# A change to a kernel

A Trainium2 kernel in Tile. Each change is traced through the code before it is run; then its result is given, and at the end why.

## The inputs

From the reference program:

~~~python
D_MODEL = 1024
BATCH = 1
SEQ = 512
DEPTH = 2
N_A = DEPTH // 2
N_B = DEPTH - N_A
POOL_WINDOWS = (2, 4, 8, 16)
N_POOL_GROUPS = len(POOL_WINDOWS)
GROUP_CH = D_MODEL // N_POOL_GROUPS
HEAD_DIM = 64
N_Q_HEADS = D_MODEL // HEAD_DIM
N_KV_HEADS = 4
Q_PER_KV = N_Q_HEADS // N_KV_HEADS
WINDOW = 128
BLOCK = 128
ROPE_THETA = 10000.0
ATTN_SCALE = 1.0 / math.sqrt(HEAD_DIM)
NEG_INF = -1e30
D_FF = 2816
CONV_WIDTH = 3
RMS_EPS = 1e-6
N_MIXERS = 2
N_A_LAYERS = (DEPTH + 1) // 2
N_B_LAYERS = DEPTH // 2
NORM_EPS = 1e-5
D_FF_2 = 4 * D_MODEL
N_MOD = 6
S5_WIDTH = D_MODEL
S5_GROUP = 16
S5_GROUPS = S5_WIDTH // S5_GROUP
S5_STATE = 64
S5_CHUNK = 128
S5_DT_MIN = 0.001
S5_DT_MAX = 0.1
M2_D_INNER = 2 * D_MODEL
M2_HEADDIM = 64
M2_HEADS = M2_D_INNER // M2_HEADDIM
M2_GROUPS = 4
M2_HPG = M2_HEADS // M2_GROUPS
M2_STATE = 128
M2_CONV = 4
M2_CHUNK = 128
M2_CONV_DIM = M2_D_INNER + 2 * M2_GROUPS * M2_STATE
M2_IN_DIM = M2_D_INNER + M2_CONV_DIM + M2_HEADS
M2_DT_MIN = 0.001
def setup_inputs(seed=0):
    out = dict(first_inputs(seed))
    for name, value in second_inputs(seed + 1).items():
        if name != "x":
            out[name + "_2"] = value
    return out
def setup_inputs(seed=0):
    import zlib
    import numpy as np
    out = dict(_drawn_inputs(seed))
    spreads = {}
    factors = {'ffn_conv_b': 3.481,
     'norm_mix_g_2': 5.718,
     'norm_mlp_g_2': 3.869,
     's5_lambda_re_2': 64.0,
     's5_lambda_im_2': 64.0,
     's5_log_dt_2': 64.0,
     's5_b_re_2': 64.0,
     's5_b_im_2': 64.0,
     's5_c_re_2': 64.0,
     's5_c_im_2': 64.0,
     's5_b_glu_2': 8.0,
     'm2_conv_b_2': 43.194,
     'm2_d_2': 52.16,
     'm2_norm_g_2': 25.917}
    for name, (base, spread) in spreads.items():
        noise = np.random.default_rng([zlib.crc32(name.encode()), seed]).standard_normal(out[name].shape)
        drawn = base * np.exp(spread * noise) if base else spread * noise
        out[name] = jnp.asarray(drawn.astype(out[name].dtype))
    for name, factor in factors.items():
        out[name] = (out[name] * factor).astype(out[name].dtype)
    return out
~~~

## The kernel

This version passes the check below. Parts that the changes do not touch are left out, as marked.

~~~python
import math
from contextlib import ExitStack, contextmanager
import numpy as np
import concourse.bass as bass
import concourse.tile as tile
from concourse import mybir
from concourse._compat import with_exitstack
from concourse.masks import make_identity
F32 = mybir.dt.float32
F32R = mybir.dt.float32r
BF16 = mybir.dt.bfloat16
I32 = mybir.dt.int32
# ... lines 13 to 17 left out
P = 128
# ... lines 19 to 50 left out
def net_kernel(ctx: ExitStack, tc: tile.TileContext, I: dict, out: bass.AP, parts=ALL):
    nc = tc.nc
    V, A, G, T = nc.vector, nc.scalar, nc.gpsimd, nc.tensor
    cst = ctx.enter_context(tc.tile_pool(name="cst", bufs=1))
# ... lines 55 to 62 left out
    def nm(s):
        uid[0] += 1
        return f"{s}_{uid[0]}"
    def at(s="a", dt=F32):
        return ap.tile([P, S], dt, tag="a", name=nm(s))
    def tt(s="t", dt=F32):
        return tp.tile([P, S], dt, tag="t", name=nm(s))
# ... lines 70 to 75 left out
    ident = cst.tile([P, P], F32, name="ident")
    make_identity(nc, ident)
# ... lines 78 to 98 left out
    def load_vecs(tiles):
        rows = []
        for t0 in (P * t for t in tiles):
            t1 = min(t0 + P, nrow)
            rt = tt("rt")[:, :P]
            rows.append((t0, t1, rt))
            for name, n in VECS:
                o = voff[name]
                a, b = max(o, t0), min(o + n, t1)
                if a < b:
                    flat = I[name]
# ... lines 110 to 115 left out
        def turn():
            for t0, t1, rt in rows:
                pt = psmm()
                T.transpose(pt[:, :t1 - t0], rt[:t1 - t0, :], ident[:t1 - t0, :t1 - t0])
# ... lines 120 to 130 left out
    def load_x():
        with tc.tile_pool(name="xld", bufs=4) as xld:
            src = I["x"].rearrange("b (t p) d -> (b t) p d", p=P)
            xt = []
            for t in range(4):
                a = xld.tile([P, D], F32, tag="xld", name=nm("xld"))
                nc.sync.dma_start(a, src[t])
                xt.append(a)
            for k in range(KD):
                pt = psmm()
                for t in range(4):
                    T.transpose(pt[:, t * P:(t + 1) * P], xt[t][:, k * P:(k + 1) * P], ident)
                V.tensor_copy(xT[k], pt)
    def wchunk(src, perm=False, gain=None, small=False, later=None):
# ... lines 145 to 154 left out
        if gain is not None:
            for k in range(a):
                g = vc(gain[0], gain[1] + k)
                A.activation(r3(hi)[:, k], r3(st)[:, k], AF.Copy, scale=g)
# ... lines 159 to 164 left out
        def split_():
            A.activation(h_, s_, AF.Copy)
            V.tensor_tensor(l_, s_, f(h_), ALU.subtract)
        split_() if later is None else later.append(split_)
# ... lines 169 to 175 left out
    def mm3(ps, wh, wl, xh, xl, first, last):
        T.matmul(ps, wh, xh, start=first, stop=False)
        T.matmul(ps, wh, xl, start=False, stop=False)
        return T.matmul(ps, wl, xh, start=False, stop=last).ins
# ... lines 180 to 221 left out
    class Norm:
# ... lines 223 to 239 left out
        def rs(self, span, eps):
# ... lines 241 to 243 left out
            for j in range(nb):
                T.matmul(ps[:, j * P:(j + 1) * P], self.acc[:, a + j * P:a + (j + 1) * P], ones, start=True, stop=True)
# ... lines 246 to 248 left out
            dg = tt("dg")
            for j in range(nb):
                V.tensor_scalar(dg[:, j * P:(j + 1) * P], ident, sr[:, j:j + 1], None, ALU.mult)
            out = ps[:, 256:256 + (b - a)]
            for j in range(nb):
                T.matmul(out[:, j * P:(j + 1) * P], ones, dg[:, j * P:(j + 1) * P], start=True, stop=True)
            return out
    def split_to(hi, lo, src, span):
        ts = slice(*span)
        hi_ = A.activation(hi[:, ts], src, AF.Copy)
# ... lines 259 to 326 left out
    class PreScale(PreNorm):
# ... lines 328 to 337 left out
        def parts(self, span):
# ... lines 339 to 341 left out
            return (lambda k: A.activation(hi[k], xT[k][:, ts], AF.Copy, scale=g[k]),
                    lambda k: V.scalar_tensor_tensor(lo[k], xT[k][:, ts], g[k], f(hi[k]), ALU.mult, ALU.subtract))
        def run(self, span):
            if self.rs is None:
                self.rs = xp.tile([P, S], F32, tag="rsx", name=nm("rsx"))
            A.activation(self.rs[:, slice(*span)], self.norm.rs(span, self.eps), AF.Copy)
# ... lines 348 to 377 left out
    def vecmat(pool, W, ncb, col, done, perm=False, queue=nc.gpsimd):
        def total(parts, cb):
            ps = psn.tile([P, 512], F32, tag="n", name=nm("pn"))
            for j in range(3):
                for q in range(4):
                    T.matmul(ps[:, 4 * q + j:4 * q + j + 1], parts[j][:, q * P:(q + 1) * P], one16,
# ... lines 384 to 388 left out
        for cb in range(ncb):
# ... lines 390 to 408 left out
            for j in range(3):
                A.activation(pv[j], av, AF.Copy)
# ... lines 411 to 415 left out
    def ada_units(pool, i):
        if not cond_set:
            cond_set.append(True)
# ... lines 419 to 426 left out
        yield from vecmat(pool, I["ada_w_2"][i], 12, lambda k: cond[:, k:k + 1], done,
                          queue=nc.sync if i else nc.gpsimd)
        if i == 0 and s5_on:
            yield from vecmat(pool, I["s5_w_in_2"][0], 2, lambda k: md(0, 0, k),
                              lambda cb, sums: V.tensor_copy(s5c[:, 4 * cb:4 * cb + 4], sums), perm=True)
    def s5_tables(pool, dr):
# ... lines 433 to 436 left out
        yield from s5_powers(pool, dr, pr, pi, cr, ci, sg, far, near)
        yield
        vr, vi = (at("s5v").rearrange("p (t g) -> p t g", t=8) for _ in range(2))
        for s in range(8):
            A.activation(vr[:, s], pr[:, 7 - s], AF.Copy)
            A.activation(vi[:, s], pi[:, 7 - s], AF.Copy, scale=sg)
        mats = s5_mats(pool, dr, pr, pi, vr, vi, cr, ci, sg)
        next(mats)
        for n in range(8):
            yield from s5_phasors(dr, n, far, near)
# ... lines 447 to 450 left out
    def s5_powers(pool, dr, pr, pi, cr, ci, sg, far, near):
# ... lines 452 to 455 left out
        for src in (I["s5_lambda_re_2"], I["s5_lambda_im_2"]):
# ... lines 457 to 459 left out
            T.transpose(pp[:, :64], t.rearrange("g e p -> g (e p)"), ident[:64, :64])
            o = sm("lamT")
            V.tensor_copy(o, pp[:, :64])
            lam.append(o)
        lr, li = lam
        dt = sm("dt")
        nc.sync.dma_start(dt, I["s5_log_dt_2"].broadcast_to([P, 64]))
# ... lines 467 to 471 left out
        G.memset(sg[:64], -1.0)
        G.memset(sg[64:], 1.0)
# ... lines 474 to 482 left out
        A.activation(cm, th, AF.Sin, scale=0.5)
# ... lines 484 to 486 left out
        V.tensor_tensor(nr, er, cm, ALU.mult)
        V.tensor_tensor(ni, er, sn, ALU.mult)
        G.memset(pr[:, 0], 1.0)
        G.memset(pi[:, 0], 0.0)
        V.tensor_tensor(pr[:, 1], nr, er, ALU.add)
        V.tensor_copy(pi[:, 1], ni)
        V.scalar_tensor_tensor(nr, er, -1.0, nr, ALU.add, ALU.add)
        t1 = sm("t1")
        V.tensor_tensor(sc, lr, lr, ALU.mult)
        V.tensor_tensor(t1, li, li, ALU.mult)
        V.tensor_tensor(sc, sc, t1, ALU.add)
        V.reciprocal(sc, sc)
        V.tensor_tensor(cr, nr, lr, ALU.mult)
        V.tensor_tensor(t1, ni, li, ALU.mult)
        V.tensor_tensor(cr, cr, t1, ALU.add)
        V.tensor_tensor(cr, cr, sc, ALU.mult)
        V.tensor_tensor(ci, ni, lr, ALU.mult)
        V.tensor_tensor(t1, nr, li, ALU.mult)
        V.tensor_tensor(ci, ci, t1, ALU.subtract)
        V.tensor_tensor(ci, ci, sc, ALU.mult)
        V.tensor_scalar(ci, ci, sg, None, ALU.mult)
        def cmul(orr, oi, ar, ai, br, bi, tmp):
            V.tensor_tensor(orr, ar, br, ALU.mult)
            V.tensor_tensor(tmp, ai, bi, ALU.mult)
            V.tensor_tensor(orr, orr, tmp, ALU.subtract)
            V.tensor_tensor(oi, ar, bi, ALU.mult)
            V.tensor_tensor(tmp, ai, br, ALU.mult)
            V.tensor_tensor(oi, oi, tmp, ALU.add)
        yield
        for w in (1, 2, 4):
            o = slice(w + 1, 2 * w + 1)
            top = [a[:, w].unsqueeze(1).broadcast_to([P, w, 64]) for a in (pr, pi)]
            tmp = tt("cm")[:, :64 * w].rearrange("p (t g) -> p t g", t=w)
            cmul(pr[:, o], pi[:, o], pr[:, 1:w + 1], pi[:, 1:w + 1], *top, tmp)
            if w > 1:
                yield
        r8 = dr["r8"]
        V.tensor_scalar(r8, ea, 8.0, None, ALU.mult)
        exp_exact(r8, scr())
        yield
        er_, ei_ = sm("e1r"), sm("e1i")
        V.tensor_scalar(er_, cm, 1.0, None, ALU.add)
        V.tensor_scalar(ei_, sn, sg, None, ALU.mult)
        turn = er_, ei_
        free = iter([(sm("e2r"), sm("e2i")), (lr, li), (dt, th), (er, nr), (ni, sc), (er_, ei_), (cm, sn), (ea, t1)])
        def squared(z):
            o, t = next(free), tt("cm")[:, :64]
            V.tensor_tensor(o[0], z[0], z[0], ALU.mult)
            V.tensor_tensor(t, z[1], z[1], ALU.mult)
            V.tensor_tensor(o[0], o[0], t, ALU.subtract)
            V.scalar_tensor_tensor(o[1], z[0], 2.0, z[1], ALU.mult, ALU.mult)
            return o
        for _ in range(3):
            turn = squared(turn)
        yield
        for tab in (near, far):
            G.memset(tab[0][:, :, 0:1], 1.0)
            G.memset(tab[1][:, :, 0:1], 0.0)
            for w in (1, 2, 4):
                by = [a.unsqueeze(2).broadcast_to([P, 64, w]) for a in turn]
                tmp = tt("cm")[:, :64 * w].rearrange("p (g t) -> p g t", t=w)
                lo, up = slice(0, w), slice(w, 2 * w)
                cmul(tab[0][:, :, up], tab[1][:, :, up], tab[0][:, :, lo], tab[1][:, :, lo], *by, tmp)
                if tab is near or w < 4:
                    turn = squared(turn)
                yield
    def s5_phasors(dr, n, far, near):
        g8 = slice(8 * n, 8 * n + 8)
        wide = lambda t: t.rearrange("p (g a b) -> p g a b", g=8, a=8)
        fr, fi = (t[:, g8].unsqueeze(3).broadcast_to([P, 8, 8, 8]) for t in far)
        nr_, ni_ = (t[:, g8].unsqueeze(2).broadcast_to([P, 8, 8, 8]) for t in near)
        for i, (a, b, c, d, op) in enumerate(((fr, nr_, fi, ni_, ALU.subtract), (fr, ni_, fi, nr_, ALU.add))):
            o, t = tt("ph"), tt("ph")
            V.tensor_tensor(wide(o), a, b, ALU.mult)
            V.tensor_tensor(wide(t), c, d, ALU.mult)
            V.tensor_tensor(o, o, t, op)
            nc.gpsimd.dma_start(dr["tab"][n][:, 512 * i:512 * i + 512], o)
            yield
    def s5_mats(pool, dr, pr, pi, vr, vi, cr, ci, sg):
        zt = tt("s5z")[:, :P]
# ... lines 567 to 575 stand in the diff
        def load(gb):
            g8 = slice(8 * gb, 8 * gb + 8)
            bs = pool.tile([P, 2, 8, 16], F32, tag="bs", bufs=1, name=nm("bs"))
            for e, (u, v) in enumerate(((bre, bim), (bim, bre))):
                nc.gpsimd.dma_start(bs[:64, e], u[g8].rearrange("g p h -> p g h"))
                nc.gpsimd.dma_start(bs[64:, e], v[g8].rearrange("g p h -> p g h"))
            cs = pool.tile([P, 2, 2, 64], F32, tag="cs", bufs=1, name=nm("cs"))
            for e, (u, v) in enumerate(((cre, cim), (cim, cre))):
                nc.gpsimd.dma_start(cs[:, e, 0], u[g8].rearrange("g h p -> (g h) p"))
                nc.gpsimd.dma_start(cs[:, e, 1], v[g8].rearrange("g h p -> (g h) p"))
            return bs, cs
        nxt = load(0)
        yield
        for gb in range(8):
            g8 = slice(8 * gb, 8 * gb + 8)
            bs, cs = nxt
            pc = bgps[0]()
            for e in range(2):
                T.transpose(pc[:, e * P:(e + 1) * P], cs[:, e].rearrange("r a p -> r (a p)"), ident)
            cc = pool.tile([P, 2, 8, 16], F32, tag="cc", bufs=1, name=nm("cc"))
# ... lines 596 to 602 stand in the diff
            cib = ci[:, g8].unsqueeze(2).broadcast_to([P, 8, 16])
            V.tensor_tensor(b0, bs[:, 0], crb, ALU.mult)
            V.tensor_tensor(tb, bs[:, 1], cib, ALU.mult)
            V.tensor_tensor(b0, b0, tb, ALU.add)
            V.tensor_tensor(b1, bs[:, 1], crb, ALU.mult)
            V.tensor_tensor(tb, bs[:, 0], cib, ALU.mult)
            V.tensor_tensor(b1, b1, tb, ALU.subtract)
            if gb < 7:
                nxt = load(gb + 1)
            yield
            for hf in range(2):
                g4 = slice(8 * gb + 4 * hf, 8 * gb + 4 * hf + 4)
                o4 = slice(4 * hf, 4 * hf + 4)
                wide = lambda t: t.rearrange("p (g t h) -> p g t h", g=4, t=8)
                cp = pool.tile([P, 4, 9, 16], F32, tag="cp", bufs=2, name=nm("cp"))
                tp8 = lambda a: a.unsqueeze(2).broadcast_to([P, 4, 8, 16])
                pw = lambda a: a[:, :, g4].rearrange("p t g -> p g t").unsqueeze(3).broadcast_to([P, 4, 8, 16])
                t = wide(tt("ct"))
                A.activation(cp[:, :, 0], cc[:, 0, o4], AF.Copy)
                V.tensor_tensor(cp[:, :, 1:], tp8(cc[:, 0, o4]), pw(pr[:, 1:]), ALU.mult)
                V.tensor_tensor(t, tp8(cc[:, 1, o4]), pw(pi[:, 1:]), ALU.mult)
                V.tensor_tensor(cp[:, :, 1:], cp[:, :, 1:], t, ALU.add)
                yield
                vp, t = wide(at("vp")), wide(tt("ct"))
# ... lines 627 to 660 stand in the diff
            tz = pool.tile([P, 8, P], F32, tag="tz", bufs=2, name=nm("tz"))
            for s in range(8):
                j = (8 - s) * 16
                nc.gpsimd.dma_start(tz[16 * s:16 * s + 16], dr["kflat"][g8, :, j:j + P].rearrange("g h j -> h g j"))
            yield
            th = pool.tile([P, 8, P], F32, tag="th", bufs=1, name=nm("th"))
            A.activation(th.rearrange("p g (h t) -> p g t h", h=16), tz.rearrange("p g (t h) -> p g t h", t=8), AF.Copy)
            nc.scalar.dma_start(dr["tab"][n][:, 3072:], th.rearrange("p g j -> p (g j)"))
            yield
    class Layer:
        def __init__(self, pre, load, head, body, tail, chain):
            self.pre, self.load, self.head, self.body, self.tail, self.chain = pre, load, head, body, tail, chain
    def seam(before, after):
        nxt = Norm()
        pre = after.pre(nxt)
        for hf in range(2):
            before.tail(hf, nxt)
            with tc.high_priority(offset=1500):
                before.chain(HALVES[hf], nxt, pre)
                if not pre.late:
                    pre.run(HALVES[hf])
        with tc.high_priority(offset=1500):
            if pre.late:
                pre.run(HALVES[0])
                pre.run(HALVES[1])
        after.load()
        after.head(0, pre)
        after.head(1, pre)
    no_bg = lambda n: None
    bg = [no_bg]
    bgps = [psmm]
    def pool_layer(fp):
        ft, sq, dh, dl, ch, xt, xr, band = [], Norm(), [], [], [], [], [], []
        S_ = {}
        ss = fp.tile([P, 8], F32, name="ss")
        rs = fp.tile([P, 4], F32, name="rstm")
        def start():
            A.activation(rs[:, 0:1], eps1, AF.Sqrt)
            src = I["x"].rearrange("b (t p) d -> (b t) p d", p=P)
            for t in range(4):
                a = [at("xld") for _ in range(2)]
                for hf in range(2):
                    nc.sync.dma_start(a[hf], src[t][:, hf * 512:(hf + 1) * 512])
                xt.append(a)
                if t == 1:
                    S_["turn"] = load_vecs((0,))
            line = Line()
            for gi in range(4):
                w = 2 << gi
                B = ht("band", F32)[:, :3 * P].rearrange("p (i t) -> p i t", i=3)
                band.append(B)
                own, nxt, fst = B[:, 0, :], B[:, 1, :], B[:, 2, :]
                keep = lambda a, d, base: line(G.affine_select(
                    a, a, pattern=[[d, P]], compare_op=ALU.is_ge, fill=0.0, base=base, channel_multiplier=-d))
                line(G.memset(B, 1.0 / w))
                keep(own, 1, 0)
                keep(own, -1, w - 1)
                keep(nxt, -1, w - 1 - P)
                for t in range(w - 1):
                    line(G.memset(fst[:, t:t + 1], 1.0 / (t + 1)))
                keep(fst, 1, 0)
                keep(fst, -1, w - 1)
            wv = I["pool_w"][0].rearrange("g (k p) n -> p (g k) n", p=P)
            for n in range(0, KD, 4):
                ch.append(wchunk(wv[:, n:n + 4, :], later=S_.setdefault("split", [])))
        def banded(hf):
            ho = HALVES[hf][0]
            line = S_.setdefault("line", Line())
            def less_token(gi):
                for o in (0, 2):
                    line(V.tensor_tensor(band[gi][:, o], band[gi][:, o], ident, ALU.subtract))
            if hf == 0:
                less_token(0)
            def stats(t):
                for i in range(2):
                    A.activation(tt("xq"), xt[t][i], AF.Square, accum_out=ss[:, 4 * i + t:4 * i + t + 1])
                line(V.tensor_tensor(ss[:, t:t + 1], ss[:, t:t + 1], ss[:, 4 + t:5 + t], ALU.add))
                A.activation(rs[:, t:t + 1], ss[:, t:t + 1], AF.Sqrt, bias=eps1, scale=1.0 / D)
                line(V.reciprocal(rs[:, t:t + 1], rs[:, t:t + 1]))
            for t in (2 * hf, 2 * hf + 1):
# ... lines 741 to 745 left out
                xr.append(a)
# ... lines 747 to 752 left out
            for k in range(KD):
# ... lines 754 to 756 left out
                for j in range(2):
                    t = 2 * hf + j
                    o = ps[:, j * P:(j + 1) * P]
                    T.matmul(o, xr[t][k // 4][:, kq], B[:, 2 if t == 0 else 0, :], start=True, stop=t == 0)
                    if t:
                        T.matmul(o, xr[t - 1][k // 4][:, kq], B[:, 1, :], start=False, stop=True)
                    pe = T.transpose(ps[:, 256 + j * P:256 + (j + 1) * P], xt[t][k // 4][:, kq], ident).ins
                if hf == 0:
                    dh.append(at("dh", F32R))
                    dl.append(at("dl", F32R))
                hi, lo = (t[k][:, ho:ho + 256] for t in (dh, dl))
                last = [A.activation(hi, ps[:, :256], AF.Copy, scale=vc("mix_pre_g", k)).ins,
# ... lines 769 to 775 left out
                else:
                    A.activation(xT[k][:, ho:ho + 256], ps[:, 256:], AF.Copy)
            return last + [pe]
        def tail_(hf, nxt):
# ... lines 780 to 782 left out
            for n in range(0, KD, 2):
                ps = psmm()
                wh, wl = ch[n // 4]
                for q in range(2):
# ... lines 787 to 791 left out
                    if hf == 0:
                        ft.append(tt("f") if n + q < 4 else at("f"))
                    A.activation(ft[n + q][:, a:b], o, AF.Copy, scale=vc("pool_scale", n + q))
# ... lines 795 to 803 left out
    def ffn_layer(l, phases, late=None, rate=3):
        win, wout = I["ffn_w_in"][l], I["ffn_w_out"][l]
# ... lines 806 to 818 left out
        def glu(j, ug, uv):
# ... lines 820 to 826 left out
            S_["ah"].append(hi)
            S_["al"].append(lo)
# ... lines 829 to 838 left out
        def down(n, ps, span, first, last):
            ts = slice(*span)
            ft = S_["ft"]
            if first:
                ft.append(at("f"))
                A.activation(ft[n], ps, AF.Copy)
# ... lines 845 to 887 left out
    def rope_tables():
        fr = tt("fr")[:1, :P]
        for i in range(32):
            G.memset(fr.rearrange("o (r i) -> o r i", r=4)[:, :, i:i + 1], float(ROPE_FREQ[i]))
        sgn = cst.tile([P, 1], F32, name="sgn")
        for r in range(4):
            G.memset(sgn[32 * r:32 * r + 32], 1.0 if r % 2 else -1.0)
        pf = psn.tile([P, 512], F32, tag="n", name="pf")
        T.matmul(pf[:, :P], fr, ones[0:1, :], start=True, stop=True)
# ... lines 897 to 899 left out
        nc.sync.dma_start(posi, I["positions"].broadcast_to([P, S]))
# ... lines 901 to 906 left out
        A.activation(cos, ang, AF.Sin, scale=0.5)
# ... lines 908 to 911 left out
    def attention_layer(cp, pa, C):
        S_ = {"ft": [], "sq": Norm()}
        wo = I["w_o"][0]
        ob = {}
        def load():
            mask = cp.tile([P, 256], F32, name="mask")
            G.memset(mask, 0.0)
            G.affine_select(mask, mask, pattern=[[-1, 256]], compare_op=ALU.is_ge, fill=-1e30, base=P,
                            channel_multiplier=1)
            G.affine_select(mask, mask, pattern=[[1, 256]], compare_op=ALU.is_gt, fill=-1e30, base=0,
                            channel_multiplier=-1)
            s0 = cp.tile([P, 16], F32, name="s0")
            nc.sync.dma_start(s0, I["sinks"].broadcast_to([P, 16]))
            snk, nsk = cp.tile([P, 16], F32, name="snk"), cp.tile([P, 16], F32, name="nsk")
            by = lambda t, pat: t.rearrange(pat, g=4, e=2)
            G.tensor_copy(by(snk, "p (g e j) -> p g e j"), by(s0, "p (g j e) -> p g e j"))
            G.tensor_scalar(nsk, snk, -1.0, None, ALU.mult)
            kz = [at("kz") for g in range(4)]
            C.update(mask=mask, snk=snk, nsk=nsk, kz=kz)
            C["kvw"] = [list(chunks(I["w_kv"], 0, KD, c0, gain=("kv_norm_g", 0))) for c0 in (0, 256)]
        def rope(dst, ps, cs, sn, v):
            qs, t2 = tt("qs"), tt("t2")
            for r in range(4):
                o = 32 * (r ^ 1)
                A.activation(qs[32 * r:32 * r + 32], ps[o:o + 32], AF.Copy)
# ... lines 937 to 939 left out
        def keys_values(hf):
            v = lambda a: a.rearrange("p (j t) -> p j t", j=2)
            half = lambda a: a[:, slice(*HALVES[hf])].unsqueeze(1).broadcast_to([P, 2, 256])
            pk, pv = psmm(), psmm()
            for ps, chs in zip((pk, pv), C["kvw"]):
# ... lines 945 to 948 left out
            rope(kr, pk, half(C["cos"]), half(C["sin"]), v)
            for n in range(2):
                for h in range(2):
                    for e in range(2):
                        A.activation(C["kz"][2 * n + h][64 * e:64 * e + 64, slice(*HALVES[hf])],
                                     kr[64 * h:64 * h + 64, 256 * n:256 * n + 256], AF.Copy, scale=0.125)
# ... lines 955 to 957 left out
        def turn_values(hf):
            vf = C["vf", hf]
            for j in range(2):
                pt = psmm()
                for n in range(2):
                    T.transpose(pt[:, n * P:(n + 1) * P], vf[:, 256 * n + j * P:256 * n + (j + 1) * P], ident)
                v2 = at("v2")[:, :256]
                V.tensor_copy(v2, pt[:, :256])
                C.setdefault("v2", []).append(v2)
        def q_proj(g):
            ps = [psmm(), psmm()]
            chs = list(chunks(I["w_q"][0], 0, KD, g * 256, gain=("mix_pre_g", 8)))
            for q in range(2):
# ... lines 971 to 975 left out
                C.setdefault(("q", g), []).append(qr)
                rope(qr, ps[q], C["cos"], C["sin"], lambda a: a)
        def o_proj(th):
# ... lines 979 to 981 left out
            for n in range(0, KD, 2):
                ps = psmm()
                chs = list(chunks(wo, 0, KD, n * P))
                for q in range(2):
# ... lines 986 to 990 left out
                    if th == 0:
                        ft.append(at("f"))
                    A.activation(ft[n + q][:, slice(*HALVES[th])], o, AF.Copy)
# ... lines 994 to 1000 left out
        def body_():
            st = {}
            def scores(g, n):
# ... lines 1004 to 1006 left out
                for j in range(2):
                    for e in range(2):
                        es_ = slice(64 * e, 64 * e + 64)
                        T.matmul(sc[:, 2 * e + j, k0:], C["q", g][j][es_, n * P:(n + 1) * P],
                                 C["kz"][g][es_, n * P - P + k0:n * P + P], start=True, stop=True)
                s = cp.tile([P, 4, 256], F32, tag="s", bufs=4, name=nm("s"))
                V.tensor_tensor(s[:, :, k0:], sc[:, :, k0:],
                                C["mask"][:, k0:].unsqueeze(1).broadcast_to([P, 4, nk]), ALU.add)
                sm = cp.tile([P, 4, 4], F32, tag="st", bufs=4, name=nm("st"))
# ... lines 1016 to 1025 left out
                G.tensor_tensor(s[:, :, k0:], s[:, :, k0:], rd.unsqueeze(2).broadcast_to([P, 4, nk]), ALU.mult)
                st[g, n] = s
            def turn(g, n):
                s, pts = st[g, n], []
                for hf in range(0 if n else 1, 2):
                    pt = psmm().rearrange("p (r q) -> p r q", r=4)
                    for r in range(4):
                        T.transpose(pt[:, r, :], s[:, r, hf * P:(hf + 1) * P], ident)
                    pT = tt("pT").rearrange("p (r q) -> p r q", r=4)
                    if hf:
                        A.activation(pT, pt, AF.Copy)
                    else:
                        V.tensor_copy(pT, pt)
                    pts.append((hf, pT))
                st[g, n] = pts
            def values(g, n):
# ... lines 1042 to 1047 left out
                for i, (hf, pT) in enumerate(pts):
                    for e in range(2):
                        T.matmul(po[64 * e:64 * e + 64, :256], C["v2"][n - 1 + hf][:, 64 * g:64 * g + 64],
# ... lines 1051 to 1054 left out
                A.activation(hi, pv, AF.Copy)
# ... lines 1056 to 1090 left out
    def mlp_layer(i):
        w1, w2 = I["mlp_w1_2"][i], I["mlp_w2_2"][i]
# ... lines 1093 to 1099 left out
        def squared(r):
            G.tensor_tensor(r, r, r, ALU.mult)
            hi, lo = split(r, at)
            S_["ah"].append(hi)
            S_["al"].append(lo)
# ... lines 1105 to 1135 left out
    def s5_layer(dr, pool, pa):
        S_ = {"gh": [None] * KD, "gl": [None] * KD}
        win, wg = I["s5_w_in_2"][0], I["s5_w_glu_2"][0]
# ... lines 1139 to 1141 left out
        def tabs(n):
            if n < KD:
                vt[n] = [at("vt") for _ in range(2)]
                for i in range(2):
                    nc.gpsimd.dma_start(vt[n][i], dr["tab"][n][:, 1024 + 512 * i:1536 + 512 * i])
                rot[n] = [at("rot") for _ in range(2)]
                for i in range(2):
                    nc.sync.dma_start(rot[n][i], dr["tab"][n][:, 512 * i:512 * i + 512])
        def ctabs(n):
            if n < KD:
                ct[n] = pool.tile([P, 2, 8, P], F32, tag="ct", bufs=2, name=nm("ct"))
                nc.gpsimd.dma_start(ct[n].rearrange("p i g j -> p (i g j)"), dr["tab"][n][:, 2048:])
        def u_out(n, ps, span=FULL):
# ... lines 1155 to 1165 left out
            nc.scalar.dma_start(dr["u"][n].rearrange("s (h g c) -> (h g) s c", h=16, g=8),
                                usc.rearrange("p (s c) -> p s c", s=8))
            U[n] = at("U")
            nc.sync.dma_start(U[n], dr["u"][n].rearrange("s (h j) -> (s h) j", h=16))
        def swapped(src):
            sw = tt("sw")
            A.activation(sw[:64], src[64:], AF.Copy)
            A.activation(sw[64:], src[:64], AF.Copy)
            return sw
        def states(n):
            cs, sn = rot.pop(n)
            dec = tt("dec")
            G.tensor_copy(g3(dec), dr["r8"][:, 8 * n:8 * n + 8].unsqueeze(2).broadcast_to([P, 8, 64]))
            G.memset(g3(dec)[:, :, 0:1], 0.0)
            pv = pa.tile([P, 512], F32, tag="pv", bufs=2, name=nm("pv"))
            for g in range(8):
                w = min(P, 512 - g * 64)
                S_["states"] = T.matmul(pv[:, g * 64:g * 64 + w], vt[n][g // 4][:, (g % 4) * P:(g % 4) * P + P],
# ... lines 1184 to 1195 left out
            G.memset(g3(x_)[:, :, 0:1], 0.0)
            V.tensor_tensor(g3(x_)[:, :, 1:], g3(st)[:, :, :63], g3(sw)[:, :, :63], ALU.add)
            xs[n] = x_
        def outputs(n):
            py = pa.tile([P, 512], F32, tag="py", bufs=1, name=nm("py"))
            for g in range(8):
                w = min(P, 512 - g * 64)
                o = py[:, g * 64:g * 64 + w]
                T.matmul(o, ct[n][:, 1, g], U[n][:, g * 64:g * 64 + w], start=True, stop=False)
                S_["last"] = T.matmul(o, ct[n][:, 0, g], xs[n][:, g * 64:g * 64 + w], start=False, stop=True).ins
            ct.pop(n), U.pop(n), xs.pop(n)
            ys = tt("ys")
            A.activation(ys, py, AF.Copy)
            nc.scalar.dma_start(dr["y"][n].rearrange("g (j c) -> j g c", c=64), g3(ys))
        def gelu(n):
            yf = tt("yf")
            nc.sync.dma_start(yf, dr["y"][n].rearrange("g (h j) -> (g h) j", h=16))
# ... lines 1213 to 1216 left out
            A.activation(c3(hi), nat, AF.Copy)
            G.tensor_tensor(c3(lo), nat, f(c3(hi)), ALU.subtract)
# ... lines 1219 to 1315 left out
    def ssd_layer(pool, dpool, pa):
        win, wout = I["m2_w_in_2"][0], I["m2_w_out_2"][0]
# ... lines 1318 to 1322 left out
        C = {}
# ... lines 1324 to 1327 left out
        def load():
            tri = pool.tile([P, P], F32, name="tri")
            G.memset(tri, 0.25)
            G.affine_select(tri, tri, pattern=[[1, P]], compare_op=ALU.is_ge, fill=0.0, base=0,
# ... lines 1332 to 1334 left out
            for c in range(4):
                nc.sync.dma_start(dtb[32 * c:32 * c + 32], I["m2_dt_bias_2"].rearrange("o h -> h o"))
                nc.sync.dma_start(alog[32 * c:32 * c + 32], I["m2_a_log_2"].rearrange("o h -> h o"))
            dv = pool.tile([P, 32], F32, name="dv")
            nc.sync.dma_start(dv, I["m2_d_2"].broadcast_to([P, 32]))
# ... lines 1340 to 1346 left out
        def steps_dt(pd):
            v, e = sm("v"), sm("e")
            for c in range(4):
                A.activation(v[32 * c:32 * c + 32], pd[96:, c * P:(c + 1) * P], AF.Copy)
# ... lines 1351 to 1377 left out
            for i, a in enumerate((dt, acs, e)):
                T.transpose(pt[:, i * P:(i + 1) * P], a, ident)
# ... lines 1380 to 1393 left out
        def bc_evac(g, pb_, pc_):
# ... lines 1395 to 1398 left out
            for c in range(4):
                T.transpose(pt[:, c * P:(c + 1) * P], bf[:, c * P:(c + 1) * P], ident)
            A.activation(bt, pt, AF.Copy, scale=0.5)
            Y[g] = dict(bf=bf, cf=cf, bt=bt)
        def proj_bc(g):
            hh, hl = S_["pre"].hi, S_["pre"].lo
            ps = []
            for c0 in (bc0 + g * P, cc0 + g * P):
                ps.append(psmm())
# ... lines 1408 to 1411 left out
        def proj_x(g):
            hh, hl = S_["pre"].hi, S_["pre"].lo
            xs = Y[g]["xs"] = [at("xs") for _ in range(4)]
            for n in (0, 2):
# ... lines 1416 to 1420 left out
                for q in range(2):
# ... lines 1422 to 1424 left out
                    for c in range(4):
                        T.transpose(pt[:, c * P:(c + 1) * P], t[:, c * P:(c + 1) * P], ident)
                    for c in range(4):
                        d = xs[c][:, (n + q) * P:(n + q + 1) * P]
                        if c % 2:
                            A.activation(d, pt[:, c * P:(c + 1) * P], AF.Copy, scale=0.5)
                        else:
                            V.tensor_scalar(d, pt[:, c * P:(c + 1) * P], 0.5, None, ALU.mult)
        def proj_z(g):
            hh, hl = S_["pre"].hi, S_["pre"].lo
            pz = [psmm() for _ in range(4)]
            for wh, wl, k0, n in chunks(win, 0, KD, g * 512, ncol=512, kmax=2):
                for t in range(4):
                    ts = slice(t * P, (t + 1) * P)
                    for k in range(n):
                        kk = k0 + k
                        T.matmul(pz[t], hh[kk][:, ts], wh[:, k], start=kk == 0, stop=False)
                        T.matmul(pz[t], hh[kk][:, ts], wl[:, k], start=False, stop=False)
                        T.matmul(pz[t], hl[kk][:, ts], wh[:, k], start=False, stop=kk == KD - 1)
# ... lines 1444 to 1446 left out
            for t in range(4):
# ... lines 1448 to 1450 left out
                gate.append(gt)
# ... lines 1452 to 1466 left out
        def bcast(a, o, d=64):
            return a[:, o:o + 8].unsqueeze(2).broadcast_to([P, 8, d])
        def st1(i):
# ... lines 1470 to 1475 left out
            nc.gpsimd.dma_start(ab.rearrange("p r l -> p (r l)"),
                                C["acd"][o:o + 8].rearrange("r l -> (r l)").unsqueeze(0).broadcast_to([P, 8 * P]))
# ... lines 1478 to 1480 left out
            T.matmul(pc[:, :P], y["bf"][:, cs], y["cf"][:, cs], start=True, stop=True)
# ... lines 1482 to 1486 left out
            G.tensor_tensor(ab, ab, cbm.unsqueeze(1).broadcast_to([P, 8, P]), ALU.mult)
            xd = tt("xd")
            G.tensor_tensor(h8(xd), h8(y["xs"][c]), bcast(tm[:, 0], o), ALU.mult)
            xe = None
            if c < 3:
                xe = tt("xe")
                G.tensor_tensor(h8(xe), h8(y["xs"][c]), bcast(tm[:, 2], o), ALU.mult)
            y[c] = [ab, decb, xd, xe]
        def st2(i):
# ... lines 1496 to 1501 left out
            for r in range(8):
                w = min(P, 512 - 64 * r)
                ins = T.matmul(pdg[:, 64 * r:64 * r + w], ab[:, r], xd[:, 64 * r:64 * r + w], start=True, stop=True)
# ... lines 1505 to 1507 left out
            if c:
                po = pb()
                T.matmul(po, y["cf"][:, cs], state, start=True, stop=True)
                V.tensor_tensor(h8(yy), h8(po), bcast(C["eac"], o), ALU.mult)
                V.tensor_tensor(yy, yy, pdg, ALU.add)
            else:
                A.activation(yy, pdg, AF.Copy)
            if c < 3:
                pst = pb()
                T.matmul(pst, y["bt"][:, cs], xe, start=True, stop=True)
                ns = tt("st")
                if state is None:
                    A.activation(ns, pst, AF.Copy)
                else:
                    G.tensor_tensor(h8(ns), h8(state), decb.unsqueeze(2).broadcast_to([P, 8, 64]), ALU.mult)
# ... lines 1523 to 1525 left out
            G.tensor_tensor(h8(sk), h8(y["xs"][c]), bcast(C["dv"], 8 * g), ALU.mult)
# ... lines 1527 to 1538 left out
        def st3(i):
# ... lines 1540 to 1542 left out
            if c == 0:
                gb = C["gb"] = pool.tile([P, 512], F32, tag="gb", bufs=1, name=nm("gb"))
                nc.gpsimd.dma_start(gb, I["m2_norm_g_2"][:, g * 512:(g + 1) * 512].broadcast_to([P, 512]))
# ... lines 1546 to 1552 left out
            V.scalar_tensor_tensor(yy, yy, rr, C["gb"], ALU.mult, ALU.mult)
        def st4(i):
# ... lines 1555 to 1564 left out
            for j in range(4):
                line(T.transpose(pt[:, j * P:(j + 1) * P], yy[:, j * P:(j + 1) * P], ident))
            for j in range(4):
                js = slice(j * P, (j + 1) * P)
                A.activation(y["yh"][j][:, cs], pt[:, js], AF.Copy)
                V.tensor_tensor(y["yl"][j][:, cs], pt[:, js], f(y["yh"][j][:, cs]), ALU.subtract)
        def head(hf, pre):
            S_["pre"] = pre
            raw = S_.setdefault("raw", {})
            def evac(i, q, ps, span):
                if hf == 0:
                    raw[i] = tt("raw")
                A.activation(raw[i][:, slice(*span)], ps, AF.Copy)
# ... lines 1578 to 1623 left out
    def finish(last, span, fin, gf):
        dst = out.rearrange("b (t p) d -> (b t) p d", p=P)
        for t in range(span[0] // P, span[1] // P):
# ... lines 1627 to 1629 left out
            for hf in range(2):
                pt = psmm()
                pts.append(pt)
                for k in range(4):
                    T.transpose(pt[:, k * P:(k + 1) * P], xT[4 * hf + k][:, t * P:(t + 1) * P], ident)
# ... lines 1635 to 1650 left out
    dr = {"r8": cst.tile([P, 64], F32, name="r8")}
    dpl = ctx.enter_context(tc.tile_pool(name="dpl", bufs=1, space=DRAM))
    dr["tab"] = dpl.tile([8, P, 4096], F32, name="d_tab")
    dr["u"] = dpl.tile([8, 8, 8192], F32, name="d_u")
    dr["y"] = dpl.tile([8, 8, 8192], F32, name="d_y")
    dr["kflat"] = dpl.tile([64, 16, 256], F32, name="d_k")
    dr["k"] = dr["kflat"].rearrange("g h (z j) -> g h z j", z=2)
# ... lines 1658 to 1674 left out
    def opened(key, **kw):
        stack = ExitStack()
        p_ = stack.enter_context(tc.tile_pool(name=key, bufs=1, reuse_waits="tile", **kw))
        open_pools.append((key, stack))
# ... lines 1679 to 1682 left out
    def start_ada(i):
        work.gens.append(ada_units(opened("adp"), i))
    def start_tables():
# ... lines 1686 to 1688 left out
        work.gens.append(s5_tables(keep, dr))
# ... lines 1690 to 1697 left out
    for name in names:
# ... lines 1699 to 1720 left out
        elif name == "ffn1":
# ... lines 1722 to 1729 left out
            if toeplitz_due:
                work.gens.append(s5_toeplitz(opened("stz"), dr))
# ... lines 1732 to 1735 left out
        else:
# ... lines 1737 to 1740 left out
            if toeplitz_due:
                work.gens.append(s5_toeplitz(opened("stz"), dr))
# ... lines 1743 to 1747 left out
            if name == "s5":
                layer = s5_layer(dr, opened("s5p"), opened("s5ps", space=PSUM))
# ... lines 1750 to 1763 left out
    if last:
        gf = fin.tile([P, D], F32, name="gf")
        nc.sync.dma_start(gf, I["final_norm_g_2"].unsqueeze(0).broadcast_to([P, D]))
    nxt = None if names[-1] in ("mlp0", "mlp1", "s5", "ssd") else Norm()
    for hf in range(2):
# ... lines 1769 to 1772 left out
_INS = [
# ... lines 1774 to 1776 left out
    "s5_lambda_im_2", "s5_log_dt_2", "s5_b_re_2", "s5_b_im_2", "s5_c_re_2", "s5_c_im_2", "s5_d_2",
# ... lines 1778 to 1794 left out
~~~

## The check

Each version is built for the chip and then run in the instruction-level simulator with its race detector on. The run must end, and the outputs must be finite and agree with the reference within bounds. A version can fail by a data race, a semaphore race, a deadlock, NaN or inf, wrong values, a read of memory that it has not written, or a refusal by the build. The simulator fills memory that was never written with NaN and refuses most reads of bytes that still belong to an earlier tile. Tile gives a tile its slot at its first write; tiles of one tag take their slots in the order in which the code first writes them, while other ready work may be reordered; a deadlock over slots is found when the kernel is built. The race detector takes semaphore waits and drains, with what follows from them, as order. Queue order serves between TensorE's matmuls and transposes, except in the row-tile case below; on another engine it does not order a compute instruction's write after an earlier compute instruction's read, whatever the distance. It also counts as data races, when nothing orders them, two engines on one PSUM bank and 32-partition quadrant, reads included; two matmuls from different row tiles of one tiling mode into one bank and quadrant; and two Pool instructions in which different Q7 cores both read or both write the same 16 partitions, the cores being counted from each operand's start partition. A wait on an engine's compute instruction covers its earlier compute instructions. Most reads of SBUF or PSUM bytes last written under another tensor's name are refused, padding included.

## Change 1, to the kernel above

~~~diff
--- before.py
+++ after.py
@@ -567,9 +567,16 @@
         V.memset(zt, 0.0)
         for gb in range(8):
             nc.gpsimd.dma_start(dr["k"][8 * gb:8 * gb + 8, :, 0].rearrange("g h j -> (g h) j"), zt)
-        dg = pool.tile([16, 64], F32, name="s5dg")
+        dg = pool.tile([P, 16], F32, name="s5dg")
+        eye = pool.tile([P, 16], F32, name="s5eye")
+        G.memset(dg, 0.0)
+        V.tensor_tensor(eye, ident[:, 0:16], ident[:, 32:48], ALU.add)
+        for i in (64, 96):
+            V.tensor_tensor(eye, eye, ident[:, i:i + 16], ALU.add)
         with nc.allow_non_contiguous_dma("4 KB"):
-            nc.sync.dma_start(dg, I["s5_d_2"][0].rearrange("(g h) -> h g", h=16))
+            for i in range(4):
+                nc.sync.dma_start(dg[32 * i:32 * i + 16],
+                                  I["s5_d_2"][0].rearrange("(n g h) -> g h n", g=4, h=16)[i])
         pend = []
         bre, bim = I["s5_b_re_2"][0], I["s5_b_im_2"][0]
         cre, cim = I["s5_c_re_2"][0], I["s5_c_im_2"][0]
@@ -596,7 +603,9 @@
             v8 = lambda o: pc[:, o:o + P].rearrange("p (g h) -> p g h", g=8)
             V.tensor_scalar(cc[:, 0], v8(0), sg, -1.0, ALU.mult, ALU.mult)
             V.tensor_scalar(cc[:, 1], v8(P), -1.0, None, ALU.mult)
-            b0 = pool.tile([P, 8, 16], F32, tag="b0", bufs=2, name=nm("b0"))
+            b9 = pool.tile([P, 9, 16], F32, tag="b0", bufs=2, name=nm("b0"))
+            b0 = b9[:, :8]
+            V.memset(b9[:, 8], 0.0)
             b1 = pool.tile([P, 8, 16], F32, tag="b1", bufs=1, name=nm("b1"))
             tb = tt("tb")[:, :P].rearrange("p (g h) -> p g h", g=8)
             crb = cr[:, g8].unsqueeze(2).broadcast_to([P, 8, 16])
@@ -627,34 +636,33 @@
                 V.tensor_tensor(vp, tp8(b0[:, o4]), pw(vr), ALU.mult)
                 V.tensor_tensor(t, tp8(b1[:, o4]), pw(vi), ALU.mult)
                 V.tensor_tensor(vp, vp, t, ALU.add)
-                pend.append((gb, hf, cp, vp, b0, dg))
+                pend.append((gb, hf, cp, vp, b9, dg, eye))
                 yield
                 if len(pend) > 1:
                     s5_store(pool, dr, *pend.pop(0))
         while pend:
             s5_store(pool, dr, *pend.pop(0))
             yield
-    def s5_store(pool, dr, gb, hf, cp, vp, b0, dg):
+    def s5_store(pool, dr, gb, hf, cp, vp, b0, dg, eye):
         g4 = slice(8 * gb + 4 * hf, 8 * gb + 4 * hf + 4)
         o4 = slice(4 * hf, 4 * hf + 4)
         c4, vt = tt("c4").rearrange("p (g h t) -> p g h t", g=4, h=16), tt("vt")
-        kt = tt("kt")[:16].rearrange("p (g j) -> p g j", g=4)
+        kt = tt("kt")[:, :P]
         tab4 = lambda i: dr["tab"][gb][:, (i + 1) * 1024:(i + 2) * 1024].rearrange("p (g j) -> p g j", g=8)[:, o4]
         A.activation(c4.rearrange("p g h t -> p g t h"), cp[:, :, 1:, :], AF.Copy)
         nc.scalar.dma_start(tab4(1), c4.rearrange("p g h t -> p g (h t)"))
         pv, pk = bgps[0](), bgps[0]()
         for g in range(4):
             T.transpose(pv[:, g * P:(g + 1) * P], vp[:, g].rearrange("p s h -> p (s h)"), ident)
-            T.matmul(pk[:16, g * P:(g + 1) * P], b0[:, 4 * hf + g, :],
+        for g in range(4):
+            T.matmul(pk[32 * g:32 * g + 32, :P], b0[:, 4 * hf + g:4 * hf + g + 2, :].rearrange("p g h -> p (g h)"),
                      cp[:, g, :8, :].rearrange("p t h -> p (t h)"), start=True, stop=True)
         A.activation(vt, pv, AF.Copy)
         nc.scalar.dma_start(tab4(0), vt.rearrange("p (g j) -> p g j", g=4))
-        A.activation(kt, pk[:16].rearrange("p (g j) -> p g j", g=4), AF.Copy)
-        dd = pool.tile([16, 4, 16], F32, tag="dd", bufs=1, name=nm("dd"))
-        G.tensor_tensor(dd, ident[:16, :16].unsqueeze(1).broadcast_to([16, 4, 16]),
-                        dg[:, g4].unsqueeze(2).broadcast_to([16, 4, 16]), ALU.mult)
-        V.tensor_tensor(kt[:, :, :16], kt[:, :, :16], dd, ALU.add)
-        nc.scalar.dma_start(dr["k"][g4, :, 1].rearrange("g h j -> h g j"), kt)
+        A.activation(kt, pk[:, :P], AF.Copy)
+        V.scalar_tensor_tensor(kt[:, :16], eye, dg[:, 2 * gb + hf:2 * gb + hf + 1], kt[:, :16], ALU.mult, ALU.add)
+        for g in range(4):
+            nc.scalar.dma_start(dr["k"][8 * gb + 4 * hf + g, :, 1], kt[32 * g:32 * g + 16])
     def s5_toeplitz(pool, dr):
         for n in range(8):
             g8 = slice(8 * n, 8 * n + 8)
~~~

### Trace

1. Hunks, in order.
 - Setup: `dg` goes from [16, 64] to [P, 16]. `eye` [P, 16] is new. There is a Pool memset of `dg`, three Vector adds over `ident` columns, and four sync DMAs in place of one.
 - Block loop: tag "b0" grows from [P, 8, 16] to [P, 9, 16]. `b0` becomes the view `b9[:, :8]`, and a Vector memset covers group 8.
 - `pend` carries `b9` and `eye`, and `s5_store` takes one more argument.
 - `s5_store`: `kt` becomes [128, 128]. The four small matmuls go to partitions 32g..32g+31, columns 0..127 of `pk`. Tag "dd" disappears, a `scalar_tensor_tensor` replaces two ops, and four stores replace one.

2. Contents of `eye`. `ident[:, 0:16]` is 1 at p = h, `ident[:, 32:48]` at p = 32+h, and the loop adds 64+h and 96+h. So `eye[32g+h, h]` = 1, and rows 16..31 of each quadrant are 0. The first add writes all 128x16 elements before the in-place adds read them. Both inputs are SBUF operands starting at partition 0, so the different-quadrant condition for two Vector inputs is absent. Each read-after-write on Vector is between accesses of a Tile tile, which are given semaphores. `ident` was written by `make_identity` at kernel start. This is the mask intended.

3. Contents of `dg`. The vector has 1024 elements; `"(n g h) -> g h n"` with g=4, h=16 gives n=16, and `[i]` is a [16, 16] view (h, n). The destination `dg[32 * i:32 * i + 16]` is [16, 16], so the shapes match. Hence `dg[32i+h, n] = d[64n + 16i + h]`.
 The use is column `2 * gb + hf`. First trip gb=0, hf=0: column 0, g=0..3, d groups 0..3. Middle gb=3, hf=1: column 7, groups 28..31, and 8*3+4+g = 28+g. Last gb=7, hf=1: column 15, groups 60..63. The mapping is exact.

4. Are rows 16..31 of `dg` unwritten when the Vector scalar is read? `G.memset(dg, 0.0)` covers every row and the DMAs overwrite part of it. The memset and DMAs overlap in one tile, so that write-after-write is tracked and waited on. Every row is initialised. The four DMAs hit disjoint partitions and are elementwise runs of 4 bytes under `allow_non_contiguous_dma`, 256 elements each; far under any descriptor bound.

5. The wider b0. `b0 = b9[:, :8]` is [P, 8, 16], so `V.tensor_tensor(b0, bs[:, 0], crb, ALU.mult)` and the `b0[:, o4]` read for `vp` keep their shapes. The stationary slice is `4 * hf + g : 4 * hf + g + 2`. At hf=0, g=0 it is 0:2; at hf=0, g=3 it is 3:5; at hf=1, g=3 it is 7:9, ending exactly at group 8. Group 8 is written by `V.memset(b9[:, 8], 0.0)`, so no NaN enters. Groups 0..7 are complete before any store of that block is traced.
 `rearrange("p g h -> p (g h)")` joins adjacent groups of 16 contiguously, giving [128, 32].

6. Does the memset, as new first write of the "b0" tile, upset slots? There are two slots. At block gb, `pend` may still hold (gb-1, hf=1); blocks gb-2 and earlier are all stored, since one entry is popped once two are waiting. So the memset for gb=2 waits on block 0, whose last store is emitted during block 1's hf=0 trip, before it in code. The memset has no other input, and stands just before the old first write on the same engine. No cycle appears. The order of first writes in tag "t" inside the store stays c4, vt, kt.

7. Positions of the matmul outputs. `pk[32 * g:32 * g + 32, :P]`, K=128, M=32, N=128: start partitions 0, 32, 64, 96. The Trainium skill's tensor-engine page states that column tiles may start at 0/32/64/96 and that the start partition of the output picks the column tile. N=128 fp32 is 512 bytes, inside a bank. The moving operand `cp[:, g, :8, :]` is still [128, 128].

8. Do the four starts clobber one another? All four have `start=True, stop=True` in the same bank. The PSUM page gives the zero region as bank times quadrants written, and each output fills a different quadrant; nothing accumulates afterwards anyway. Are they different row tiles? Each uses all 128 rows with `b0` and `cp` from partition 0, so there is one row tile and only column tiles differ; the page allows different column tiles in one bank on disjoint partitions. The transposes write `pv`, another PSUM tile, hence another bank.

9. Reading `pk`. `A.activation(kt, pk[:, :P], AF.Copy)` reads 128 partitions by 128 columns. The four matmuls write exactly 4x32 partitions by 128 columns, so no unwritten byte is read. Rows 32g+16..32g+31 hold products of the following group's `b0` with this group's `cp`: finite and discarded. In the last case they are zero. ScalarE reads after the matmuls through Tile's dependencies.

10. The diagonal. `V.scalar_tensor_tensor(kt[:, :16], eye, dg[:, c:c+1], kt[:, :16], ALU.mult, ALU.add)` is eye·dg + kt. Row 32g+h gains d at column h, matching the old `dd` added to the first 16 columns of each group. All operands are F32 in SBUF from partition 0; output coincides exactly with the second input, element for element, and two tensor inputs exclude the two-port mode. In-place use is therefore harmless.

11. The stores. `dr["k"]` is (g, h, z, j) = (64, 16, 2, 128). `dr["k"][8 * gb + 4 * hf + g, :, 1]` is [16, 128], and `kt[32 * g:32 * g + 16]` is [16, 128]. At gb=7, hf=1, g=3 the index is 63. Every (group, z=1) is written once, as before, while `zt` fills z=0. The source keeps its partitions in dim 0. The later `dr["kflat"]` reads are of the same DRAM tile, with dependencies on all four writes. The slot of `kt` is released after all four.

12. Arguments and space. The tuple (gb, hf, cp, vp, b9, dg, eye) matches the new signature; `g4` is merely unused. Per partition: dg shrinks by 192 bytes, dd's 256 vanish, eye adds 64 and b0 adds 2x64. The raw byte total falls, so no space refusal is suggested.

13. Weighing. No ordering, shape or value fault was found. The riskiest new access is the stationary slice 7:9 reaching the ninth group, closed by `V.memset(b9[:, 8], 0.0)`; next is the 128-row PSUM read, closed by the four 32-wide outputs. A remaining doubt is a builder check on the fp32 column tile at partition 96, which the skill lists as legal. The forecast is that the version passes.

Verdict before the run: it passes the check (chance of passing: 87 in 100).

### Result

The version passed the check. It also gave the right result on a Trainium2 chip.

## Why change 1 passed

A near version read memory that it had not written, or went out of bounds:

~~~text
RuntimeError: Attempt to read data for psum tensor pb_400_2187 (id: 62) accessed memory that's potentially conflicting with
  - pb_206_1100 (line 1694, id: 39)
~~~

From that version to this one:

~~~diff
--- before.py
+++ after.py
@@ -604,5 +604,7 @@
             V.tensor_scalar(cc[:, 0], v8(0), sg, -1.0, ALU.mult, ALU.mult)
             V.tensor_scalar(cc[:, 1], v8(P), -1.0, None, ALU.mult)
-            b0 = pool.tile([P, 8, 16], F32, tag="b0", bufs=2, name=nm("b0"))
+            b9 = pool.tile([P, 9, 16], F32, tag="b0", bufs=2, name=nm("b0"))
+            b0 = b9[:, :8]
+            V.memset(b9[:, 8], 0.0)
             b1 = pool.tile([P, 8, 16], F32, tag="b1", bufs=1, name=nm("b1"))
             tb = tt("tb")[:, :P].rearrange("p (g h) -> p g h", g=8)
@@ -635,5 +637,5 @@
                 V.tensor_tensor(t, tp8(b1[:, o4]), pw(vi), ALU.mult)
                 V.tensor_tensor(vp, vp, t, ALU.add)
-                pend.append((gb, hf, cp, vp, b0, dg, eye))
+                pend.append((gb, hf, cp, vp, b9, dg, eye))
                 yield
                 if len(pend) > 1:
@@ -654,5 +656,5 @@
             T.transpose(pv[:, g * P:(g + 1) * P], vp[:, g].rearrange("p s h -> p (s h)"), ident)
         for g in range(4):
-            T.matmul(pk[32 * g:32 * g + 16, :P], b0[:, 4 * hf + g, :],
+            T.matmul(pk[32 * g:32 * g + 32, :P], b0[:, 4 * hf + g:4 * hf + g + 2, :].rearrange("p g h -> p (g h)"),
                      cp[:, g, :8, :].rearrange("p t h -> p (t h)"), start=True, stop=True)
         A.activation(vt, pv, AF.Copy)
~~~

The place that could break is `A.activation(kt, pk[:, :P], AF.Copy)`, which now reads all 128 partitions of a PSUM tile, where the old code read `pk[:16]`. Every byte it reads must have been written under this tile's own name.

The line that keeps it right is the matmul into `pk[32 * g:32 * g + 32, :P]`. Its stationary operand is two neighbouring groups of 16 channels, hence 32 columns, and four of them cover partitions 0 to 127 by 128 columns. The last slice, at `hf` = 1 and `g` = 3, is 7:9, so it needs a ninth group; `V.memset(b9[:, 8], 0.0)` writes it.

The near version wrote only `pk[32 * g:32 * g + 16, :P]`. Partitions 16–31 of each quadrant then still held the bytes of an earlier tile in that bank. The message fits this: a read under `pb_400_2187` met bytes belonging to `pb_206_1100`. It does not name the reading line; but the only PSUM writes that differ between the two versions are the matmuls into `pk`, and the full-height `A.activation(kt, pk[:, :P], AF.Copy)` is the one read of `pk`.

The rule, that most reads of bytes last written under another tensor's name are refused, comes from the check's text and the message. The extra rows are never stored: `kt[32 * g:32 * g + 16]` skips them.

The trace in hindsight. Step 9 decided it: four 32-by-128 outputs cover the 128-by-128 read of `pk`. Step 5 closed the slice 7:9 with the memset of group 8. Recounted: the `dg` columns (0, 7, 15), the groups (28 to 31 for `gb` = 3, `hf` = 1), the start partitions and the bytes saved in step 12 all agree with the code. Step 6 argued slots from the printed `pend` logic only. The doubt in step 13 about the output at partition 96 is settled by the simulator pass for the build and by the chip's right result for the hardware.

To carry over. When small matmul outputs are spread over the 32-partition quadrants of a PSUM tile and evacuated by one full-height read, check that the matmuls write every row that read covers, padding rows included, and that any widened operand slice ends inside written data.
